# A change to a kernel

A Trainium2 kernel in Tile. Each change is traced through the code before it is run; then its result is given, and at the end why.

## The inputs

From the reference program:

~~~python
D_MODEL = 1024
BATCH = 1
SEQ = 1024
DEPTH = 1
GRID_W = 64
N_Q_HEADS = 8
N_KV_HEADS = 2
HEAD_DIM = 64
ATTN_WIDTH = N_Q_HEADS * HEAD_DIM
KV_WIDTH = N_KV_HEADS * HEAD_DIM
Q_BLOCK = 128
ROPE_THETA = 10000.0
DN_HEADS = 8
DN_HEAD_DIM = 64
DN_WIDTH = DN_HEADS * DN_HEAD_DIM
CONV_WIDTH = 5
CHUNK = 64
N_BRANCHES = 2
N_EXPERTS = 16
CAPACITY_FACTOR = 2
D_EXPERT = 1024
EPS = 1e-6
IN_SPLITS = (ATTN_WIDTH, KV_WIDTH, KV_WIDTH, DN_WIDTH, DN_WIDTH, DN_WIDTH, DN_WIDTH, 2 * DN_HEADS, 2 * DN_HEADS, N_BRANCHES * D_MODEL)
D_IN = sum(IN_SPLITS)
kernel_name = "hybrid_gqa_gdn_ec_moe_block"
_drawn_inputs = setup_inputs
def setup_inputs(seed: int = 0) -> dict:
    key = jax.random.key(seed)
    ks = jax.random.split(key, 24)
    f32 = jnp.float32
    def nrm(k, shape, fan_in):
        return jax.random.normal(k, shape, f32) * (fan_in ** -0.5)
    def gain(k, shape):
        return 1.0 + 0.02 * jax.random.normal(k, shape, f32)
    dt = jnp.exp(jax.random.uniform(ks[11], (DEPTH, 2, DN_HEADS), f32, np.log(1e-3), np.log(1e-1)))
    return {
        'x': jax.random.normal(ks[0], (BATCH, SEQ, D_MODEL), f32),
        'c': jax.random.normal(ks[1], (BATCH, D_MODEL), f32),
        'w_ada': nrm(ks[2], (DEPTH, D_MODEL, 6 * D_MODEL), D_MODEL),
        'b_ada': 0.01 * jax.random.normal(ks[3], (DEPTH, 6 * D_MODEL), f32),
        'norm1_w': gain(ks[4], (DEPTH, D_MODEL)),
        'w_in': nrm(ks[5], (DEPTH, D_MODEL, D_IN), D_MODEL),
        'q_norm_w': gain(ks[6], (DEPTH, HEAD_DIM)),
        'k_norm_w': gain(ks[7], (DEPTH, HEAD_DIM)),
        'conv_w': nrm(ks[8], (DEPTH, CONV_WIDTH, 3 * DN_WIDTH), CONV_WIDTH),
        'a_log': jnp.log(jax.random.uniform(ks[9], (DEPTH, 2, DN_HEADS), f32, 1.0, 16.0)),
        'dt_bias': dt + jnp.log(-jnp.expm1(-dt)),
        'dn_norm_w': gain(ks[10], (DEPTH, DN_HEAD_DIM)),
        'w_attn_up': nrm(ks[12], (DEPTH, ATTN_WIDTH, D_MODEL), ATTN_WIDTH),
        'w_dn_up': nrm(ks[13], (DEPTH, DN_WIDTH, D_MODEL), DN_WIDTH),
        'w_o': nrm(ks[14], (DEPTH, D_MODEL, D_MODEL), D_MODEL),
        'norm2_w': gain(ks[15], (DEPTH, D_MODEL)),
        'w_router': nrm(ks[16], (DEPTH, D_MODEL, N_EXPERTS), D_MODEL),
        'w_gate': nrm(ks[17], (DEPTH, N_EXPERTS, D_MODEL, D_EXPERT), D_MODEL),
        'w_up': nrm(ks[18], (DEPTH, N_EXPERTS, D_MODEL, D_EXPERT), D_MODEL),
        'w_down': nrm(ks[19], (DEPTH, N_EXPERTS, D_EXPERT, D_MODEL), D_EXPERT),
    }
def setup_inputs(seed=0):
    import zlib
    import numpy as np
    out = dict(_drawn_inputs(seed))
    spreads = {}
    factors = {'b_ada': 3.378,
     'norm1_w': 3.487,
     'q_norm_w': 8.0,
     'k_norm_w': 8.0,
     'dn_norm_w': 5.019,
     'norm2_w': 2.842}
    for name, (base, spread) in spreads.items():
        noise = np.random.default_rng([zlib.crc32(name.encode()), seed]).standard_normal(out[name].shape)
        drawn = base * np.exp(spread * noise) if base else spread * noise
        out[name] = __import__('jax').numpy.asarray(drawn.astype(out[name].dtype))
    for name, factor in factors.items():
        out[name] = (out[name] * factor).astype(out[name].dtype)
    return out
~~~

## The kernel

This version passes the check below. Parts that the changes do not touch are left out, as marked.

~~~python
from contextlib import ExitStack
import numpy as np
import concourse.bass as bass
import concourse.tile as tile
from concourse import mybir
F = mybir.dt.float32
R = mybir.dt.float32r
I32 = mybir.dt.int32
U32 = mybir.dt.uint32
BF = mybir.dt.bfloat16
AF = mybir.ActivationFunctionType
OP = mybir.AluOpType
AX = mybir.AxisListType
PSUM = bass.MemoryType.PSUM
DRAM = bass.MemoryType.DRAM
D = 1024
S = 1024
NT = 8
C_Q, C_K, C_V, C_DQ, C_DK, C_DV, C_DZ, C_BA, C_G = 0, 512, 640, 768, 1280, 1792, 2304, 2816, 2848
EPS = 1e-6
NEXP = 16
CAP = 128
INV = 8
NGA = 5
QKV = 0, 2, 4
DLY = 3
# ... lines 27 to 33 stand in the diff
PLACE = {4: (0, 0), 5: (0, 64), 6: (1, 0), 7: (0, 0)}
JOINS = 5, 7
RING = ['wraw', 'wraw', 'wh', 'wh', 'wl', 'g7', 'g8', 'g3', 'g4', 'g5', 'g6', 'g17', 'g18', 'g12', 'g11', 'g9', 'g10', 'g13', 'e0', 'e1', 'e2', 'hTh4', 'hTh5', 'g1', 'g2', 'g14', 'g15', 'wl', 'g16', 'hTl5', 'g0']
SETS = [('hTh0', 'hTl0'), ('hTh1', 'hTl1'), ('hTh2', 'hTl2'), ('hTh3', 'hTl3')]
EARLY = {1: 4, 2: 3, 5: 4}
FIRST = ((C_BA, 32), (C_DK, 128), (C_DV, 128))
# ... lines 40 to 42 left out
    same = (a // 64) == (b // 64)
# ... lines 44 to 72 left out
class K:
# ... lines 74 to 77 left out
    def pool(self, st, name, bufs=1, space=None, side=None):
        kw = dict(name=name, bufs=bufs)
        if space is not None:
            kw["space"] = space
        if side is not None:
            kw["side"] = side
        if space is not DRAM:
            kw["reuse_waits"] = "tile"
        return st.enter_context(self.tc.tile_pool(**kw))
# ... lines 87 to 97 left out
        for _ in range(3):
# ... lines 99 to 114 left out
    def split(self, pool, src, shape, tag, bufs=None):
        nc = self.nc
        hi = pool.tile(shape, R, name=tag + "h", tag=tag + "h", bufs=bufs)
        lo = pool.tile(shape, R, name=tag + "l", tag=tag + "l", bufs=bufs)
# ... lines 119 to 123 left out
    def setup(self):
# ... lines 125 to 133 left out
        self.ones = cp.tile([128, 128], F, name="ones")
        nc.vector.memset(self.ones, 1.0)
        self.one = cp.tile([128, 1], R, name="one")
        nc.scalar.copy(self.one, self.ones[:, 0:1])
        i = self.i
        rows = cp.tile([128, 128], F, name="rows")
# ... lines 140 to 146 left out
        self.rows = rows
    def start(self):
        nc, i = self.nc, self.i
        with ExitStack() as st:
            pp = self.pa
            xp = self.pool(st, "xload", bufs=3)
            wp = self.pool(st, "adaw", bufs=3)
# ... lines 154 to 160 left out
            for k in range(8):
                wt = wp.tile([128, 2, 8, 128], F, name="wt", bufs=3)
                for s in range(2):
                    c0 = s * D + k * 128
# ... lines 165 to 172 left out
            prow = pp.tile([128, 128], F, name="tr", bufs=2)
# ... lines 174 to 177 left out
            cs = self.cp.tile([128, 8], F, name="cs")
# ... lines 179 to 197 left out
                    pt = pp.tile([128, 4, 128], F, name="tr", bufs=2)
# ... lines 199 to 201 left out
            pj = [self.pair(), self.pair(), [pp.tile([128, 512], F, name="dn", bufs=2) for _ in range(2)]]
            self.hTh, self.hTl = [], []
            def mods(k):
                wt = wts[k]
                acc = wp.tile([128, 2, 128], F, name="acc", bufs=2)
                nc.vector.tensor_scalar(acc, wt[:, :, 0], cs[:, 0:1], None, op0=OP.mult)
                for kk in range(1, 7):
                    nc.vector.scalar_tensor_tensor(acc, wt[:, :, kk], cs[:, kk:kk + 1], acc, op0=OP.mult, op1=OP.add)
                pm = pp.tile([128, 2], F, name="tr", bufs=2)
                for s in range(2):
                    nc.tensor.matmul(pm[:, s:s + 1], wt[:, s, 7], cs[:, 7:8], start=True, stop=False,
                                     skip_group_check=True)
                    nc.tensor.matmul(pm[:, s:s + 1], acc[:, s], self.ones[:, 0:1], start=False, stop=True,
                                     skip_group_check=True)
                mod = sp.tile([128, 2], F, name="mod", bufs=8)
                nc.vector.tensor_add(mod, pm, colt[:, 16 + k:32:8])
                g1 = sp.tile([128, 1], F, name="g1", bufs=8)
                nc.vector.scalar_tensor_tensor(g1, mod[:, 1:2], 1.0, colt[:, 8 + k:9 + k], op0=OP.add, op1=OP.mult)
                return mod, g1
            m = [mods(k) for k in range(2)]
            for k in range(8):
                mod, g1 = m[k]
                hi = self.hp.tile([128, S], R, name=f"hTh{k}")
                lo = self.hp.tile([128, S], R, name=f"hTl{k}")
                nc.scalar.activation(hi, xt[:, k], AF.Identity, bias=mod[:, 0:1], scale=g1)
                h = xp.tile([128, S], F, name="x", bufs=8)
                nc.scalar.activation(h, xt[:, k], AF.Identity, bias=mod[:, 0:1], scale=g1)
                nc.vector.tensor_sub(lo, h, hi.bitcast(F))
                self.hTh.append(hi)
                self.hTl.append(lo)
                if k + 2 < 8:
                    m.append(mods(k + 2))
                for (wh, wl, n), ps in zip(first, pj):
                    self.proj_k(ps, wh, wl, n, k)
            return pj
    def proj_load(self, col, n=128, pool=None, queue=None):
        nc = self.nc
        pool = pool or self.wp
        raw = pool.tile([128, 8, n], F, name="wraw", bufs=2)
        (queue or nc.gpsimd).dma_start(raw[:, :, :n], self.i["w_in"][0, :, col:col + n].rearrange("(k p) c -> p k c", p=128))
        wh = pool.tile([128, 8, n], R, name="wh", bufs=2)
# ... lines 243 to 248 stand in the diff
            for q in range(2):
                self.nc.tensor.matmul(ps[q][:n], w[:, k, :n], x[k][:, q * 512:(q + 1) * 512],
                                      start=(k == 0 and w is wh and x is self.hTh), stop=(k == 7 and w is wl))
    def proj_ahead(self, col):
        self.ahead[col] = self.proj_load(col)
    def proj(self, col, n=128):
        wh, wl = self.ahead.pop(col, None) or self.proj_load(col, n)
        ps = self.pair()
        for k in range(8):
            self.proj_k(ps, wh, wl, n, k)
        return ps
    def dn_group(self, kind, p, ps=None):
        nc, sp = self.nc, self.ap
        col = {"q": C_DQ, "k": C_DK, "v": C_DV}[kind] + p * 128
        g = {"q": 0, "k": 4, "v": 8}[kind] + p
        ps = ps or self.proj(col)
# ... lines 265 to 271 left out
        for t in range(1, 5):
            nc.vector.scalar_tensor_tensor(y, xc[:, t:t + S], w(t), y, op0=OP.mult, op1=OP.add)
        th = sp.tile([128, S], F, name="th", bufs=1)
        nc.scalar.activation(th, y, AF.Tanh, scale=0.5)
        nc.vector.scalar_tensor_tensor(y, th, 1.0, y, op0=OP.add, op1=OP.mult)
        if kind != "v":
            yv = y.rearrange("p (n x c) -> p n x c", x=2, c=64)
            kv = self.kq[p].rearrange("p (n x) s c -> p n x s c", x=2)
            for x in range(2):
                pos = x if kind == "k" else 1 - x
                nc.scalar.copy(kv[:, :, x, pos, :], yv[:, :, x, :])
# ... lines 283 to 286 left out
            pt = self.pa.tile([128, 4, 128], F, name="tr", bufs=2)
# ... lines 288 to 308 left out
        if kind == "k":
# ... lines 310 to 312 left out
            vs = sp.tile([128, 16], F, name="vs", bufs=4)
            nc.vector.scalar_tensor_tensor(vs, r, 0.5, sk, op0=OP.mult, op1=OP.mult)
            self.vs[p] = vs
    def dn_gates(self, ps):
# ... lines 317 to 320 left out
        pt = self.pa.tile([128, NT, 32], F, name="tr", bufs=2)
# ... lines 322 to 354 left out
        gs = self.fp.tile([128, 2, NT, 2, 8], R, name="gs", tag="y", bufs=2)
# ... lines 356 to 360 left out
        eg = sp.tile([128, NT, 2, 16], F, name="eg", tag="sq", bufs=1)
# ... lines 362 to 365 left out
            pe = self.pa.tile([128, NT, 2, 8], F, name="tr", bufs=2)
# ... lines 367 to 370 left out
            pg = self.pa.tile([128, NT, 2, 4], F, name="tr", bufs=2)
# ... lines 372 to 377 left out
        pd = self.pa.tile([128, NT, 2, 8], F, name="tr", bufs=2)
# ... lines 379 to 386 left out
        for d, turn in ((0, lambda a: a), (1, rev1)):
            nc.scalar.copy(gls[:, :, d * 4:d * 4 + 4], turn(gl[:, :, d * 4:d * 4 + 4]))
        egs = self.ab.tile([128, 2, 16, 8], F, name="egs")
        ev = eg.rearrange("p j x e -> p (j x) e")
        for x in range(2):
            for s in range(2):
                lo, hi = (slice(64 * y, 64 * y + 64) for y in ((x + s) % 2, (1 - x + s) % 2))
                nc.scalar.copy(egs[lo, s, x::2, :], ev[lo, x::2, 0:8])
                nc.scalar.copy(egs[hi, s, x::2, :], rev1(ev[hi, 1 - x::2, 8:16]))
        self.egs, self.gls, self.dk = egs, gls, dk
    def dn_scalars(self):
# ... lines 398 to 411 left out
        for x in range(2):
            rows = slice(64 * x, 64 * x + 64)
# ... lines 414 to 426 left out
    def dn_tile(self, j):
        nc, sp = self.nc, self.ap
        pgs = [self.pa.tile([128, 2, 4, 64], F, name="dn", bufs=2) for _ in range(2)]
        for h in range(8):
            p, hp = divmod(h, 2)
            hb = 64 * hp
            for x in range(2):
                kk = self.kq[p][hb:hb + 64, 2 * j + x, x, :]
                qq = self.kq[p][hb:hb + 64, 2 * j + x, 1 - x, :]
                for s, rhs in enumerate((kk, qq)):
                    nc.tensor.matmul(pgs[hp][64 * x:64 * x + 64, s, p, :], kk, rhs, start=True, stop=True,
                                     skip_group_check=True)
        nat = lambda t: t.rearrange("p (q e c) -> p e q c", e=2, c=64)
        for d in range(2):
            inc = (self.LE, self.GE)[d][:, None, 0:64].to_broadcast([128, 8, 64])
            pD = self.pa.tile([128, 512], F, name="tr", bufs=2)
# ... lines 443 to 449 left out
            at = sp.tile([128, 512], F, name="at", bufs=2)
# ... lines 451 to 457 left out
            for x in range(2):
                n = 2 * j + x
                rows = lambda b, e: nn[64 * x + 32 * b:64 * x + 32 * b + 32].rearrange(
# ... lines 461 to 468 left out
    def dn_invert(self, pool, parts):
        nc = self.nc
        nbs, ws, tmps = self.nb, [], []
        for d in range(2):
# ... lines 473 to 477 left out
            ws.append(w)
            tmps.append(pool.tile([128, 2, 32, 32], F, name=f"wtmp{d}"))
        total, cost = sum(q * (32 - q) + 60 for q in range(1, 32)), 0
        for q in range(1, 32):
            sub = []
            with self.tc.manual_schedule(engines={mybir.EngineType.DVE}):
                for d, (nb, w, tmp) in enumerate(zip(nbs, ws, tmps)):
                    j = 32 - q if d == 0 else q - 1
                    rows = slice(0, j) if d == 0 else slice(j + 1, 32)
                    cols = slice(j, 32) if d == 0 else slice(0, j + 1)
                    shp = [128, 2, rows.stop - rows.start, cols.stop - cols.start]
                    t = tmp[:, :, rows, cols]
                    nc.vector.tensor_mul(t, nb[:, :, rows, j:j + 1].to_broadcast(shp),
                                         w[:, :, j:j + 1, cols].to_broadcast(shp))
                    sub.append((w[:, :, rows, cols], t))
# ... lines 493 to 495 left out
            if cost >= total / parts:
                cost -= total / parts
                yield
        for d in range(2):
            nc.sync.dma_start(self.w_d[d], ws[d].rearrange("p b s c -> p (b s c)"))
            nc.scalar.copy(tmps[d][:, 0], ws[d][:, d].rearrange("p s c -> p c s"))
            nc.scalar.dma_start(self.wt_d[d], tmps[d][:, 0].rearrange("p c s -> p (c s)"))
# ... lines 503 to 509 stand in the diff
        self.pt = self.misc.tile([128, 8, 32], F, name="pt")
        t = u("g2", (128, 2, 8, 64), name="W")
        self.W = [t[:, x] for x in range(2)]
        nc.gpsimd.memset(t, 0.0)
        self.Ot = [u(f"g{3 + k}", (128, 2, 512), name="O") for k in range(4)]
        self.kv = [u(f"g{7 + k}", (128, 2, 512), name="kv") for k in range(2)]
        self.sa = u("g9", (128, 2, 8, 64), name="sa")
        self.kqs = [u(f"g{10 + d}", (128, 2, 4, 128), name="kqs") for d in range(2)]
        t = [u(f"g{12 + k}", (128, 2, 8, 64), name="st") for k in range(4)]
        self.X, self.tq, self.mw2 = t[0][:, 0], t[0][:, 1], t[1][:, 0].rearrange("p h c -> p (h c)")
        self.va, self.vb, self.sg = t[1][:, 1], t[2][:, 0], t[2][:, 1]
# ... lines 521 to 527 stand in the diff
    def scan_load(self, t):
        nc = self.nc
        w = self.W[t % 2]
        nf, at, kv = self.nf, self.sa[:, t % 2], self.kv[t % 2]
        kq, quads = [], []
        ns = (t, 15 - t)
        for d, n in enumerate(ns):
            x = n % 2
            src = self.w_d[d].rearrange("(n h) (b s c) -> n b s h c", h=8, b=2, s=32)
            nsrc = self.n_d[d, n].rearrange("h s c -> s h c")
            for b in range(2):
                nc.sync.dma_start(w[64 * x + 32 * b:64 * x + 32 * b + 32, :, b * 32:b * 32 + 32], src[n, b])
            f, o = slice(64 * x + 32 * d, 64 * x + 32 * d + 32), slice(64 * x + 32 - 32 * d, 64 * x + 64 - 32 * d)
            nc.sync.dma_start(nf[f], nsrc)
            nc.sync.dma_start(self.wt[f], self.wt_d[d].rearrange("(n h) (c s) -> n c h s", h=8, s=32)[n])
            quads.append((f, o, slice(32 * d, 32 * d + 32), slice(32 - 32 * d, 64 - 32 * d)))
        for d, n in enumerate(ns):
            r = slice(64 * (n % 2), 64 * (n % 2) + 64)
            k = self.kqs[d][:, t % 2]
            nc.sync.dma_start(k, self.kq_d[n])
            kq.append(k)
            nc.sync.dma_start(kv[r], self.kv_d[n // 2, r])
            nc.sync.dma_start(at[r].rearrange("p h c -> p (h c)"), self.a_d[d, n // 2, r])
        return w, at, kv, kq, nf, quads
    def scan_merge(self, ops):
        nc = self.nc
        w, nf, quads = ops[0], ops[4], ops[5]
        wt, pt = self.wt, self.pt
        pq = self.pa.tile([128, 8, 32], F, name="tr", bufs=2)
        for h in range(8):
            for f, o, cf, co in quads:
                nc.tensor.matmul(pq[o, h], nf[f, h], wt[f, h], start=True, stop=True, skip_group_check=True)
        for f, o, cf, co in quads:
            nc.scalar.activation(pt[o], pq[o], AF.Copy, scale=-1.0)
        yield
        pr = self.pa.tile([128, 8, 32], F, name="tr", bufs=2)
        for h in range(8):
            for f, o, cf, co in quads:
                nc.tensor.matmul(pr[f, h], pt[o, h], w[o, h, co], start=True, stop=True, skip_group_check=True)
        for f, o, cf, co in quads:
            nc.scalar.copy(w[f, :, co], pr[f])
    def scan_step(self, t, ops):
        nc = self.nc
        w, at, kv, kq = ops[:4]
        ns = (t, 15 - t)
        rs = [slice(64 * (n % 2), 64 * (n % 2) + 64) for n in ns]
        os = [slice(64 - 64 * (n % 2), 128 - 64 * (n % 2)) for n in ns]
        x = self.X
        tq = self.tq
# ... lines 577 to 585 stand in the diff
        nc.vector.tensor_mul(tq, pk[1], eg(1))
        ot = self.O(min(t, 15 - t))
        if t > 7:
            nc.vector.tensor_add(tq, tq, ot)
        yield
        pv = self.pa.tile([128, 8, 64], F, name="dn", bufs=2)
        for h in range(8):
            for r in rs:
                nc.tensor.matmul(pv[r, h], w[r, h], x[r, h], start=True, stop=True, skip_group_check=True)
        va = self.va
        vb = self.vb
        bs = lambda s: self.bs[:, t, s, :].unsqueeze(2).to_broadcast([128, 8, 64])
# ... lines 598 to 600 left out
        yield
        if t < 15:
            sg = self.sg
            nc.vector.tensor_mul(sg, self.Sc, self.gls[:, t].unsqueeze(2).to_broadcast([128, 8, 64]))
            pu = [self.pa.tile([128, 4, 64], F, name=n, bufs=2) for n in ("dn", "tr")]
            for h in range(8):
                hr = slice(64 * (h % 2), 64 * (h % 2) + 64)
                for d, r in enumerate(rs):
                    nc.tensor.matmul(pu[d][hr, h // 2], kv[r, 0, h * 64:h * 64 + 64], vb[r, h],
# ... lines 610 to 618 stand in the diff
                nc.tensor.matmul(po[os[d], h], at[rs[d], h], va[rs[d], h], start=True, stop=True,
                                 skip_group_check=True)
        nc.vector.tensor_add(ot, tq, po)
    def scan_post(self, m):
        nc = self.nc
        o = self.O(m)
        sq, pool = self.osq, self.misc
        zt = self.zt.rearrange("p (g t) -> p g t", g=4)
        ns = sorted((m, 15 - m), key=lambda n: 1 - n % 2)
        for b, n in enumerate(ns):
# ... lines 629 to 634 stand in the diff
        nc.vector.tensor_scalar(ss, ss, 1.0 / 64, None, op0=OP.mult)
        nc.vector.scalar_tensor_tensor(v, self.ssqs[:, m], 64 * EPS, ss, op0=OP.mult, op1=OP.add)
        r = self.rsqrt(pool, v, 8, "ro")
        on = self.on
        nc.vector.tensor_mul(on, o, r.unsqueeze(2).to_broadcast([128, 8, 64]))
        yield
        pt = self.pa.tile([128, 4, 128], F, name="tr", bufs=2)
        for p in range(4):
            self.transpose(pt[:, p], on[:, 2 * p:2 * p + 2].rearrange("p h c -> p (h c)"))
        dn = self.dnf.rearrange("p (g t) -> p g t", g=4)
        nc.vector.scalar_tensor_tensor(dn, pt, self.colt[:, 92:93], zt, op0=OP.mult, op1=OP.mult)
        for b, n in enumerate(ns):
            nc.sync.dma_start(self.dn_d[:, :, n * 64:n * 64 + 64].rearrange("g p t -> p g t"),
                              dn[:, :, 64 * b:64 * b + 64])
    def rope_weights(self):
        nc, i = self.nc, self.i
        self.rw = self.misc.tile([128, 2, 2, 64], F, name="rw")
        for m, nm in enumerate("qk"):
            w = i[nm + "_norm_w"]
            nc.sync.dma_start(self.rw[:, m, 0], w.to_broadcast([128, 64]))
            wv = w.rearrange("o (a s f) -> o a s f", a=2, s=2)
            tv = self.rw[:, m, 1].rearrange("p (a s f) -> p a s f", a=2, s=2)
            for s in range(2):
                nc.sync.dma_start(tv[:, :, s], wv[:, :, 1 - s].to_broadcast([128, 2, 16]))
        nc.vector.tensor_scalar(self.rw[:, 0], self.rw[:, 0], 0.125, None, op0=OP.mult)
    def attn_prep(self, j, wk, psp):
        nc = self.nc
        sl = slice(j * 128, (j + 1) * 128)
        raw = wk.tile([128, 6, 128], F, name="qraw", bufs=1)
        nc.sync.dma_start(raw, self.qkv_d[:, :, sl].rearrange("g p t -> p g t"))
        rp = wk.tile([128, 2, 64], F, name="rp", bufs=1)
        nc.sync.dma_start(rp.rearrange("p a c -> p (a c)"), self.rope_d[:, j * 128:(j + 1) * 128])
        yield
        tab = wk.tile([128, 2, 2, 64], F, name="tab", bufs=1)
        for m in range(2):
            nc.gpsimd.tensor_mul(tab[:, m], rp, self.rw[:, m])
        pq = psp.tile([128, 512], F, name="tr", bufs=2)
        for g in range(4):
            self.transpose(pq[:, g * 128:(g + 1) * 128], raw[:, g])
        pk = psp.tile([128, 256], F, name="tr", bufs=2)
# ... lines 675 to 692 stand in the diff
            sv = tab[:, m, 1].rearrange("p (a s f) -> p a s f", a=2, s=2)
# ... lines 694 to 712 stand in the diff
            for h in range(4):
                src = hl[:, b * 4 + h].rearrange("p s c -> p (s c)") if b < 2 else \
                    kk[:, h // 2, h % 2].rearrange("p t c -> p (t c)")
                self.transpose(pt[:, h], src)
            t = wk.tile([128, 4, 128], R, name="qst", bufs=2)
# ... lines 718 to 720 left out
    def attn_load(self, bp):
        nc = self.nc
        self.kT = [bp.tile([128, 2, S], R, name=f"kT{a}") for a in range(2)]
        self.qTs = [bp.tile([128, 512], R, name=f"qT{n}") for n in range(2)]
        self.vS = bp.tile([128, NT, 2, 128], R, name="vS")
        self.rv = self.misc.tile([128, 8, NT], F, name="rv")
        nc.sync.dma_start(self.kT[0].bitcast(F), self.kT_d[0:2].rearrange("h p t -> p h t"))
        for n in range(2):
            nc.sync.dma_start(self.qTs[n].bitcast(F), self.qT_d[0, :, n * 512:(n + 1) * 512])
        nc.sync.dma_start(self.vS.bitcast(F), self.vS_d.rearrange("j p (a c) -> p j a c", a=2))
        nc.sync.dma_start(self.kT[1].bitcast(F), self.kT_d[2:4].rearrange("h p t -> p h t"))
    def attn_setup(self):
        self.aP = [self.unit(g, (128, 2, 512), R, name="aP") for g in ("g17", "g18", "g12")]
# ... lines 734 to 736 left out
    def attn_sums(self, g):
# ... lines 738 to 741 left out
        ps = self.pa.tile([128, 512], F, name="dn", bufs=2)
# ... lines 743 to 746 left out
        hi, lo = self.hTh[4 + g], self.hTl[4 + g]
        eng = nc.gpsimd if g < 3 else nc.vector
        for q in range(2):
            qs = slice(q * 512, (q + 1) * 512)
# ... lines 751 to 757 left out
    def attn_scores(self, h, half, i):
# ... lines 759 to 763 left out
        ps = self.pa.tile([128, 2, 512], F, name="pj", bufs=2)
        for s in range(2):
            for kh in range(2):
                nc.tensor.matmul(ps[:, kh], qT[:, i * 128:(i + 1) * 128],
                                 self.kT[a][:, s, kh * 512:(kh + 1) * 512], start=(s == 0), stop=(s == 1),
                                 skip_group_check=True)
        m = self.misc.tile([128, 1], F, name="am", bufs=4)
        ps = ps.rearrange("p a k -> p (a k)")
        nc.vector.reduce_max(m, ps, axis=AX.X, negate=True)
        p = self.unit(("wraw", "wraw", "wh", "wh", "wl", "wl", "g7", "g8")[half * 4 + i], name="ap")
        nc.scalar.activation(p, ps, AF.Exp, bias=m, scale=1.0, accum_out=self.rv[:, h, half * 4 + i:half * 4 + i + 1])
        return p
    def attn_values(self, h, half, ps4, c, po):
        nc = self.nc
        pt = self.pa.tile([128, 4, 128], F, name=PT[c % len(PT)], bufs=2)
# ... lines 779 to 785 left out
        yield
# ... lines 787 to 789 left out
    def attn_out(self, h, half, po):
        b = 64 * (h % 2)
        r, o = slice(b, b + 64), slice(64 - b, 128 - b)
        q = slice(half * 512, (half + 1) * 512)
        t = self.ans[h // 2 % 2]
        self.nc.scalar.copy(t[r, q], po[o])
        self.nc.vector.tensor_add(t[r, q], t[r, q], po[r])
    def mod_tiles(self, mw, macc):
        self.mw, self.macc = mw, macc
    def mods(self, g0, g1):
# ... lines 800 to 805 stand in the diff
            row, q = divmod(g, 2)
            return row, slice(q * 512, (q + 1) * 512), 2 * D + row * D + q * 512
        g, k = divmod(n - DLY, 8)
        if k == 7 and g >= g0:
# ... lines 810 to 820 stand in the diff
            nc.sync.dma_start(self.mod_d[row:row + 1, qs], mb)
        if n < 8 * g1:
            g, k = divmod(n, 8)
            c0 = place(g)[2]
            w, acc = self.mw[n % len(self.mw)], self.macc[:, g % 2]
            nc.sync.dma_start(w, i["w_ada"][0, k * 128:(k + 1) * 128, c0:c0 + 512])
            if k:
# ... lines 828 to 901 stand in the diff
        with ExitStack() as stm:
            self.ab = self.pool(self.root, "ab")
            dnp = self.pool(stm, "dn_d", space=DRAM)
            self.kq_d = dnp.tile([16, 128, 4, 128], F, name="kq_d")
            self.kv_d = dnp.tile([NT, 128, 2, 512], F, name="kv_d")
            self.qT_d = dnp.tile([8, 128, S], F, name="qT_d")
            self.kT_d = dnp.tile([4, 128, S], F, name="kT_d")
            self.vS_d = dnp.tile([NT, 128, 256], F, name="vS_d")
            self.rv_d = dnp.tile([8, S], F, name="rv_d")
            self.mod_d = dnp.tile([4, D], F, name="mod_d")
# ... lines 912 to 924 left out
            self.hp = self.pool(self.root, "hT", side="right")
            self.wp = self.pool(self.root, "win", side="right")
            self.pa = self.pool(self.root, "pa", space=PSUM)
            self.ahead = {}
            self.lo = nc.vector
            first = self.start()
            self.fp = self.pool(self.root, "fill")
# ... lines 932 to 934 left out
            self.mod_tiles([nbp.tile([128, 512], F, name=f"mw{n}") for n in range(MWB)],
                           nbp.tile([128, 2, 512], F, name="macc"))
            mods = self.mods(0, MODG)
# ... lines 938 to 940 left out
            with ExitStack() as st2:
                self.ap = self.pool(st2, "dnprep", side="right")
                self.kq = [self.ap.tile([128, 16, 2, 64], F, name=f"kq{p}") for p in range(4)]
# ... lines 944 to 950 left out
                for p in range(4):
                    for kind in "kvq":
                        self.dn_group(kind, p, {("k", 0): first[1], ("v", 0): first[2]}.get((kind, p)))
                        mod(MODS[0])
# ... lines 955 to 965 left out
            with ExitStack() as st2:
                fills = [(self.qkv_group, C_Q, g) for g in range(3, 6)]
                fills += [(self.gate_group, C_G, g) for g in range(NGA)]
                iv = self.pool(st2, "invert", side="right")
                inv = self.dn_invert(iv, INV)
                for n, (f, c, g) in enumerate(fills):
# ... lines 972 to 975 left out
                    next(inv, None)
                    mod(MODS[1])
                for _ in inv:
                    pass
                mod(1000)
                self.lo = nc.vector
            stn.close()
            self.G = self.pool(self.root, "G")
            self.misc = self.pool(self.root, "misc")
            sta = ExitStack()
            ak = self.pool(sta, "aprep", side="right")
            self.scan_setup()
# ... lines 988 to 994 stand in the diff
            self.naP = 0
            self.attn_setup()
            for u in range(16):
                po = self.pa.tile([128, 512], F, name="tr", bufs=2)
                nxt, vals = [], []
                for i in range(4):
                    for c in (2 * i, 2 * i + 1):
                        if u < 15 and c % 2 == 0:
                            nxt.append(self.attn_scores((u + 1) // 2, (u + 1) % 2, i))
                        vals.append(self.attn_values(u // 2, u % 2, ps4, c, po))
                        next(vals[-1])
                        if len(vals) > 2:
                            next(vals.pop(0), None)
                    if i == 2 and u and u % 4 == 0:
                        self.attn_sums(u // 4 - 1)
                while vals:
                    next(vals.pop(0), None)
                self.attn_out(u // 2, u % 2, po)
                ps4 = nxt
# ... lines 1014 to 1016 left out
            sta.close()
            self.merge()
    def dn_split(self, g):
        nc = self.nc
        hi, lo = self.hTh[g], self.hTl[g]
        for q in range(2):
            qs = slice(q * 512, (q + 1) * 512)
            t = self.dnx[:, q]
            nc.sync.dma_start(t, self.dn_d[g, :, qs])
            nc.scalar.copy(hi[:, qs], t)
            nc.gpsimd.tensor_sub(lo[:, qs], t, hi[:, qs].bitcast(F))
    def qkv_group(self, g):
        nc = self.nc
        ps = self.proj(C_Q + g * 128)
        for q in range(2):
            t = self.fp.tile([128, 512], F, name="y", bufs=2)
            nc.scalar.copy(t, ps[q])
            nc.scalar.dma_start(self.qkv_d[g, :, q * 512:(q + 1) * 512], t)
    def dz_group(self, g):
        nc = self.nc
        ps = self.proj(C_DZ + g * 128)
        for q in range(2):
            th = self.fp.tile([128, 512], F, name="y", bufs=2)
            nc.scalar.activation(th, ps[q], AF.Tanh, scale=0.5)
            nc.vector.scalar_tensor_tensor(th, th, 1.0, ps[q], op0=OP.add, op1=OP.mult)
            nc.sync.dma_start(self.dz_d[g, :, q * 512:(q + 1) * 512], th)
    def late_fill(self):
        nc = self.nc
        late = [(C_DZ, self.dz_d, g) for g in range(4)] + [(C_G, self.gate_d, g) for g in range(NGA, 16)]
        w = self.proj_load(late[0][0] + late[0][2] * 128)
# ... lines 1047 to 1057 stand in the diff
                                         start=(k == 0 and a is wh and x is self.hTh), stop=(k == 7 and a is wl))
                        yield
            for q in range(2):
                th = self.fp.tile([128, 512], F, name="y", bufs=2)
                nc.scalar.activation(th, ps[q], AF.Tanh, scale=0.5)
                if c == C_DZ:
                    nc.vector.scalar_tensor_tensor(th, th, 1.0, ps[q], op0=OP.add, op1=OP.mult)
                (nc.sync if c == C_DZ else nc.scalar).dma_start(dst[g, :, q * 512:(q + 1) * 512], th)
    def gate_group(self, g):
        nc = self.nc
        ps = self.proj(C_G + g * 128)
        for q in range(2):
            th = self.fp.tile([128, 512], F, name="y", bufs=2)
            nc.scalar.activation(th, ps[q], AF.Tanh, scale=0.5)
            nc.scalar.dma_start(self.gate_d[g, :, q * 512:(q + 1) * 512], th)
    def merge(self):
        nc, i, u = self.nc, self.i, self.unit
        self.ring, self.sets, self.split_ahead, self.nsplit = [], [], [], 0
        raws = [u(g, (128, 2, 4, 128), name="uraw") for g in ("g1", "g2")]
        ths = [u(g, (128, 2, 512), name="uth") for g in ("g16", "g0")]
        uws = [u(g, (128, 2, 4, 128), R, name="uw") for g in ("g14", "g15")]
        self.choice_setup()
        self.m = [[u(g, (128, 2, 512), name="m") for g in gs]
                  for gs in (("g3", "g4", "g5", "g6"), ("g17", "g18", "g12", "g11"))]
        wor = [u(g, name="wor") for g in ("wraw", "wraw", "wh", "wh", "wl", "wl", "g7", "g8")]
        self.hi = self.hTh[0:4] + self.hTl[0:4]
        self.lo_ = [u(g, dt=R, name="wol") for g in ("g9", "g10", "g13", "e0", "e1", "e2")] + self.hTh[4:6]
        order = [(1, 0)] + [t for g in range(1, 8) for t in ((1, g), (0, g - 1))] + [(0, 7)]
        for n, (x, g) in enumerate(order):
            raw = raws[n // 2 % 2][:, n % 2]
            src = i["w_dn_up"] if x else i["w_attn_up"]
            nc.sync.dma_start(raw, src[0, :, g * 128:(g + 1) * 128].rearrange("(k p) c -> p k c", p=128))
            wh, wl = (uws[n % 2][:, y] for y in range(2))
            nc.scalar.copy(wh, raw)
            nc.vector.tensor_sub(wl, raw, wh.bitcast(F))
            hi, lo = (t[0:4] if x else t[4:8] for t in (self.hTh, self.hTl))
            pss = self.pair()
            for q, ps in enumerate(pss):
                qs = slice(q * 512, (q + 1) * 512)
# ... lines 1097 to 1122 left out
    def w_o(self):
        nc, i, u, wk = self.nc, self.i, self.unit, self.ep
        self.mhl = [[u(g, (128, 8, 128), R, name="mhl") for g in gs] for gs in (("g1", "g2"), ("g14", "g15"))]
        for ps, _ in self.wo_tile(0):
# ... lines 1127 to 1133 left out
        for t, row in ((sh2, 1), (g2, 2), (self.gt2, 3)):
# ... lines 1135 to 1140 left out
        rows = wk.tile([24, 128], F, name="rrows", bufs=1)
        for r, src in enumerate((self.mod_d[1:2], self.mod_d[2:3], i["norm2_w"])):
            nc.sync.dma_start(rows[r * 8:r * 8 + 8], src.rearrange("o (k p) -> (o k) p", p=128))
        pc = self.pa.tile([128, 128], F, name="tr", bufs=2)
# ... lines 1145 to 1148 left out
        pr = self.pa.tile([128, NEXP], F, name="tr", bufs=2)
# ... lines 1150 to 1177 left out
    def wo_tile(self, j):
# ... lines 1179 to 1185 left out
        pq = self.pair()
        steps = [(k, qs) for k in range(8) for qs in ((0, 1),)] if j < 7 else [(k, (q,)) for q in range(2) for k in range(8)]
        for s, (k, qs) in enumerate(steps):
# ... lines 1189 to 1193 left out
    def wo_post(self, j, pq, g2, sh2, wr, rc, wk):
# ... lines 1195 to 1198 left out
        for q in range(2):
            qs = slice(q * 512, (q + 1) * 512)
            nc.vector.tensor_add(x[:, qs], x[:, qs], pq[q])
            pt = self.pa.tile([128, 4, 128], F, name="dn", bufs=2)
# ... lines 1203 to 1213 left out
        pl = self.pa.tile([128, NEXP], F, name="tr", bufs=2)
# ... lines 1215 to 1220 left out
        s = wk.tile([128, 1], F, name="rs", bufs=2)
# ... lines 1222 to 1224 left out
        pa = self.pa.tile([128, 128], F, name="tr", bufs=2)
# ... lines 1226 to 1243 left out
    def choice_setup(self):
# ... lines 1245 to 1253 left out
        self.slot = cp.tile([128, NT, NEXP], F, name="slot")
# ... lines 1255 to 1289 left out
    def sort_tile(self, t, pool, n):
# ... lines 1291 to 1293 left out
        src = self.sc[:n + 32, t]
# ... lines 1295 to 1315 left out
        x, _ = self.sort_tile(0, pool, NEXP)
# ... lines 1317 to 1334 left out
        pt = self.pa.tile([128, NEXP], F, name="tr", bufs=2)
# ... lines 1336 to 1340 left out
        pn = self.pa.tile([128, NEXP], F, name="tr", bufs=2)
        for j in range(NT):
            nc.tensor.matmul(pn, self.tri[:, 1], m[:, j, 0], start=(j == 0), stop=(j == NT - 1))
        pp = self.pa.tile([128, NT, 2, NEXP], F, name="dn", bufs=2)
# ... lines 1345 to 1366 left out
        pt = self.pa.tile([128, 4, 128], F, name="dn", bufs=2)
# ... lines 1368 to 1382 left out
        raw = self.unit(place, name="er")
# ... lines 1384 to 1391 left out
        raw, (hi, lo) = self.ring[n].rearrange("p (k c) -> p k c", k=2), self.sets[n % len(SETS)]
# ... lines 1393 to 1402 left out
        def weights(after=None):
# ... lines 1404 to 1408 left out
            pt = self.pa.tile([128, 4, 128], F, name="dn", bufs=2)
# ... lines 1410 to 1447 left out
            py = [self.pa.tile([128, 512], F, name="tr", bufs=2) for _ in range(2)]
# ... lines 1449 to 1474 left out
def kernel(**inputs):
# ... lines 1476 to 1484 left out
    for name, a in zip(("masks", "rope"), shape_constants()):
        arrays[f"const_{name}_dram"] = a
        consts.append(nc.dram_tensor(f"const_{name}_dram", a.shape, F, kind="ExternalInput").ap())
# ... lines 1488 to 1492 left out
~~~

## The check

Each version is built for the chip and then run in the instruction-level simulator with its race detector on. The run must end, and the outputs must be finite and agree with the reference within bounds. A version can fail by a data race, a semaphore race, a deadlock, NaN or inf, wrong values, a read of memory that it has not written, or a refusal by the build. The simulator fills memory that was never written with NaN and refuses most reads of bytes that still belong to an earlier tile. Tile gives a tile its slot at its first write; tiles of one tag take their slots in the order in which the code first writes them, while other ready work may be reordered; a deadlock over slots is found when the kernel is built.

## Change 1, to the kernel above

~~~diff
--- before.py
+++ after.py
@@ -27,7 +27,7 @@
 MWB = 3
 MODG = 5
 MODS = 2, 2, 2
-FILL = 12, 10, 8, 8, 48
+FILL = 8, 10, 10, 10, 48
 END = 6, 6, 6, 6
 POSTS = 0.2, 0.5
 PT = "dn", "tr", "dn"
@@ -243,6 +243,16 @@
         wl = pool.tile([128, 8, n], R, name="wl", bufs=2)
         nc.scalar.copy(wh[:, :, :n], raw[:, :, :n])
         self.lo.tensor_sub(wl[:, :, :n], raw[:, :, :n], wh[:, :, :n].bitcast(F))
+        return wh, wl
+    def raw_load(self, col):
+        raw = self.wp.tile([128, 8, 128], F, name="wraw", bufs=2)
+        self.nc.gpsimd.dma_start(raw, self.i["w_in"][0, :, col:col + 128].rearrange("(k p) c -> p k c", p=128))
+        return raw
+    def raw_split(self, raw):
+        wh = self.wp.tile([128, 8, 128], R, name="wh", bufs=2)
+        wl = self.wp.tile([128, 8, 128], R, name="wl", bufs=2)
+        self.nc.scalar.copy(wh, raw)
+        self.lo.tensor_sub(wl, raw, wh.bitcast(F))
         return wh, wl
     def proj_k(self, ps, wh, wl, n, k):
         for w, x in ((wh, self.hTh), (wh, self.hTl), (wl, self.hTh)):
@@ -503,7 +513,7 @@
         yield
     def scan_setup(self):
         nc, u = self.nc, self.unit
-        self.St = u("g0", (128, 2, 4, 128), name="St")
+        self.mb = u("g0", (128, 2, 512), name="mb")[0:1, 0]
         t = u("g1", name="Sc")
         self.Sc = t[:, 0:512].rearrange("p (h c) -> p h c", c=64)
         self.nf, self.wt = (t[:, x:x + 256].rearrange("p (h c) -> p h c", c=32) for x in (512, 768))
@@ -521,7 +531,6 @@
         self.osq, self.on = t[3][:, 0], t[3][:, 1]
         t = u("g16", (128, 2, 512), name="dz")
         self.dnf, self.zt = t[:, 0], t[:, 1]
-        nc.vector.memset(self.St, 0.0)
         nc.vector.memset(self.Sc, 0.0)
     def O(self, s):
         return self.Ot[s // 2][:, s % 2].rearrange("p (h c) -> p h c", c=64)
@@ -577,9 +586,11 @@
         pk = [self.pa.tile([128, 8, 64], F, name="dn", bufs=2) for _ in range(2)]
         for y, rows in zip(pk, (rs, os)):
             for p in range(4):
-                for d, r in enumerate(rows):
-                    nc.tensor.matmul(y[r, 2 * p:2 * p + 2, :].rearrange("p h c -> p (h c)"), kq[d][:, p, r],
-                                     self.St[:, d, p, :], start=True, stop=True, skip_group_check=True)
+                for turn in ((0, 1), (1, 0)):
+                    for d, hp in enumerate(turn):
+                        hr, r = slice(64 * hp, 64 * hp + 64), rows[d]
+                        nc.tensor.matmul(y[r, 2 * p + hp], kq[d][hr, p, r], self.Sc[hr, d * 4 + p],
+                                         start=True, stop=True, skip_group_check=True)
         eg = lambda s: self.egs[:, s, t].unsqueeze(2).to_broadcast([128, 8, 64])
         nc.vector.tensor_mul(x, pk[0], eg(0))
         nc.vector.tensor_sub(x, kv[:, 1].rearrange("p (h c) -> p h c", c=64), x)
@@ -610,9 +621,6 @@
                                      start=True, stop=True, skip_group_check=True)
             for d in range(2):
                 nc.vector.tensor_add(self.Sc[:, d * 4:d * 4 + 4], sg[:, d * 4:d * 4 + 4], pu[d])
-                for hp in range(2):
-                    hr = slice(64 * hp, 64 * hp + 64)
-                    nc.scalar.copy(self.St[hr, d, :, hr], self.Sc[hr, d * 4:d * 4 + 4])
         po = self.pa.tile([128, 8, 64], F, name="dn", bufs=2)
         for h in range(8):
             for d in range(2):
@@ -629,6 +637,7 @@
             nc.sync.dma_start(zt[:, :, 64 * b:64 * b + 64],
                               self.dz_d[:, :, n * 64:n * 64 + 64].rearrange("g p t -> p g t"))
         nc.scalar.activation(sq, o, AF.Square)
+        yield
         ss = pool.tile([128, 8], F, name="oss", bufs=2)
         nc.vector.tensor_reduce(ss, sq, axis=AX.X, op=OP.add)
         v = pool.tile([128, 8], F, name="ov", bufs=2)
@@ -675,18 +684,28 @@
         for g in range(2):
             self.transpose(pk[:, g * 128:(g + 1) * 128], raw[:, 4 + g])
         sq = wk.tile([128, 640], F, name="asq", bufs=1)
+        xq = wk.tile([128, 8, 64], F, name="xnq", bufs=1)
+        xk = wk.tile([128, 2, 64], F, name="xnk", bufs=1)
+        vv = pk[:, 128:256].rearrange("p (a c) -> p a c", c=64)
+        vs = wk.tile([128, 2, 2, 64], R, name="vst", bufs=1)
+        nc.scalar.copy(xq.rearrange("p h c -> p (h c)"), pq)
         nc.scalar.activation(sq[:, 0:512], pq, AF.Square)
+        nc.scalar.copy(vs[:, :, 0], vv)
+        nc.scalar.copy(xk.rearrange("p h c -> p (h c)"), pk[:, 0:128])
         nc.scalar.activation(sq[:, 512:640], pk[:, 0:128], AF.Square)
+        nc.vector.tensor_sub(vs[:, :, 1], vv, vs[:, :, 0].bitcast(F))
+        nc.sync.dma_start(self.vS_d[j], vs.rearrange("p a s c -> p (a s c)").bitcast(F))
+        yield
         ss = wk.tile([128, 10], F, name="ass", bufs=2)
         nc.vector.tensor_reduce(ss, sq.rearrange("p (h c) -> p h c", c=64), axis=AX.X, op=OP.add)
         nc.vector.tensor_scalar(ss, ss, 1.0 / 64, EPS, op0=OP.mult, op1=OP.add)
         r = self.rsqrt(wk, ss, 10, "ra")
+        yield
         rot = sq.rearrange("p (h c) -> p h c", c=64)
-        for nm, src, h0, nh in (("q", pq, 0, 8), ("k", pk, 8, 2)):
+        turned = []
+        for nm, xn, h0, nh in (("q", xq, 0, 8), ("k", xk, 8, 2)):
             m = 0 if nm == "q" else 1
-            xn = wk.tile([128, nh, 64], F, name="xn" + nm, bufs=1)
-            nc.vector.tensor_mul(xn, src[:, 0:nh * 64].rearrange("p (h c) -> p h c", c=64),
-                                 r[:, h0:h0 + nh].unsqueeze(2).to_broadcast([128, nh, 64]))
+            nc.vector.tensor_mul(xn, xn, r[:, h0:h0 + nh].unsqueeze(2).to_broadcast([128, nh, 64]))
             t2 = wk.tile([128, nh, 64], F, name="t2" + nm, bufs=1)
             xv = xn.rearrange("p h (a s f) -> p h a s f", a=2, s=2)
             tv = t2.rearrange("p h (a s f) -> p h a s f", a=2, s=2)
@@ -694,19 +713,18 @@
             for s in range(2):
                 nc.vector.tensor_mul(tv[:, :, :, s], xv[:, :, :, 1 - s],
                                      sv[:, None, :, s].to_broadcast([128, nh, 2, 16]))
+            turned.append((m, xn, t2, h0, nh))
+        yield
+        for m, xn, t2, h0, nh in turned:
             nc.vector.tensor_mul(xn, xn, tab[:, m, 0:1, :].to_broadcast([128, nh, 64]))
             nc.vector.tensor_add(rot[:, h0:h0 + nh], xn, t2)
         hl = wk.tile([128, 10, 2, 64], F, name="hl", bufs=1)
         nc.scalar.copy(hl[:, :, 0].bitcast(R), rot)
+        yield
         nc.vector.tensor_sub(hl[:, :, 1], rot, hl[:, :, 0])
         kk = wk.tile([128, 2, 2, 2, 64], F, name="kk", bufs=1)
-        nc.gpsimd.tensor_copy(kk[:, :, :, 0], hl[:, 8:10])
-        nc.gpsimd.tensor_copy(kk[:, :, :, 1], hl[:, 8:10])
-        vv = pk[:, 128:256].rearrange("p (a c) -> p a c", c=64)
-        vs = wk.tile([128, 2, 2, 64], R, name="vst", bufs=1)
-        nc.scalar.copy(vs[:, :, 0], vv)
-        nc.vector.tensor_sub(vs[:, :, 1], vv, vs[:, :, 0].bitcast(F))
-        nc.sync.dma_start(self.vS_d[j], vs.rearrange("p a s c -> p (a s c)").bitcast(F))
+        for c in range(2):
+            nc.scalar.copy(kk[:, :, :, c], hl[:, 8:10])
         for b in range(3):
             yield
             pt = psp.tile([128, 4, 128], F, name="tr", bufs=2)
@@ -800,6 +818,44 @@
         for n in range(8 * g0, 8 * g1 + DLY):
             self.mod_step(n, g0, g1)
             yield True
+    def mod_place(self, g):
+        row, q = divmod(g, 2)
+        return row, slice(q * 512, (q + 1) * 512), 2 * D + row * D + q * 512
+    def mods_late(self, g0, g1):
+        nc, i = self.nc, self.i
+        done = None
+        for n0 in range(8 * g0, 8 * g1, len(self.mw)):
+            ns = range(n0, min(n0 + len(self.mw), 8 * g1))
+            for n in ns:
+                g, k = divmod(n, 8)
+                c0 = self.mod_place(g)[2]
+                nc.sync.dma_start(self.mw[n - n0], i["w_ada"][0, k * 128:(k + 1) * 128, c0:c0 + 512])
+                if k == 7:
+                    nc.sync.dma_start(self.mb, i["b_ada"][:, c0:c0 + 512])
+            yield True
+            if done is not None:
+                self.mod_sum(done)
+                done = None
+            for n in ns:
+                yield True
+                g, k = divmod(n, 8)
+                acc = self.macc[:, g % 2]
+                if k:
+                    nc.vector.scalar_tensor_tensor(acc, self.mw[n - n0], self.cs[:, k:k + 1], acc, op0=OP.mult, op1=OP.add)
+                else:
+                    nc.vector.tensor_scalar(acc, self.mw[n - n0], self.cs[:, 0:1], None, op0=OP.mult)
+                if k == 7:
+                    done = g
+            yield True
+        if done is not None:
+            self.mod_sum(done)
+    def mod_sum(self, g):
+        nc = self.nc
+        row, qs, _ = self.mod_place(g)
+        ps = self.pa.tile([128, 512], F, name="tr", bufs=2)
+        nc.tensor.matmul(ps[0:1], self.ones[:, 0:1], self.macc[:, g % 2], start=True, stop=True)
+        nc.vector.tensor_add(self.mb, self.mb, ps[0:1])
+        nc.sync.dma_start(self.mod_d[row:row + 1, qs], self.mb)
     def mod_step(self, n, g0, g1):
         nc, i = self.nc, self.i
         def place(g):
@@ -810,11 +866,7 @@
             row, qs, c0 = place(g)
             ps = self.pa.tile([128, 512], F, name="tr", bufs=2)
             acc = self.macc[:, g % 2]
-            hi, lo = (self.fp.tile([128, 512], R, name="y", bufs=2) for _ in range(2))
-            nc.scalar.copy(hi, acc)
-            nc.gpsimd.tensor_sub(lo, acc, hi.bitcast(F))
-            for s, t in enumerate((hi, lo)):
-                nc.tensor.matmul(ps[0:1], self.one, t, start=(s == 0), stop=(s == 1))
+            nc.tensor.matmul(ps[0:1], self.ones[:, 0:1], acc, start=True, stop=True)
             mb = self.fp.tile([128, 512], F, name="y", bufs=2)[0:1]
             nc.sync.dma_start(mb, i["b_ada"][:, c0:c0 + 512])
             nc.vector.tensor_add(mb, mb, ps[0:1])
@@ -828,74 +880,58 @@
                 nc.vector.scalar_tensor_tensor(acc, w, self.cs[:, k:k + 1], acc, op0=OP.mult, op1=OP.add)
             else:
                 nc.vector.tensor_scalar(acc, w, self.cs[:, 0:1], None, op0=OP.mult)
-    @staticmethod
-    def in_turn(gs):
-        for g in gs:
-            yield from g
-            yield
     def scan(self, late, ak, sta):
         behind = []
         def fill(n):
             for _ in range(n):
                 next(late, None)
-        def some(n):
-            for _ in range(n):
-                if behind:
-                    g = behind.pop(0)
-                    if next(g, 0) is None:
-                        behind.append(g)
-        def begin(g):
-            if next(g, 0) is None:
-                behind.append(g)
-        cur = iter(())
-        ops = self.scan_load(0)
-        prep = self.attn_prep(0, ak, self.pa)
-        next(prep)
-        fill(FILL[4])
-        for _ in self.scan_merge(ops):
-            fill(6)
-        for t in range(16):
-            nxt = self.scan_load(t + 1) if t < 15 else None
-            step = self.scan_step(t, ops)
-            next(step)
-            merge = self.scan_merge(nxt) if nxt else iter(())
-            for _ in cur:
-                pass
-            if prep:
-                cur = prep
-                begin(prep)
-            prep = self.attn_prep(t + 1, ak, self.pa) if t < 7 else None
-            if prep:
-                next(prep)
-            fill(FILL[0])
-            next(merge, None)
-            next(step)
-            fill(FILL[1])
-            some(1)
-            next(step, None)
-            next(merge, None)
-            fill(FILL[2])
-            some(1)
-            fill(FILL[3])
-            if t > 7:
-                begin(self.scan_post(15 - t))
-            some(2)
-            if t == 8:
-                while behind:
-                    some(1)
-                sta.close()
-                self.attn_load(self.pool(sta, "attn", side="right"))
-            ops = nxt
-            for _ in range(MODS[2]):
-                next(self.more, None)
+        def slot():
+            for g in behind[:]:
+                if next(g, 0) == 0:
+                    behind.remove(g)
+        ET = mybir.EngineType
+        with self.tc.manual_schedule(engines={ET.DVE, ET.PE, ET.Activation, ET.SP}):
+            ops = self.scan_load(0)
+            behind.append(self.attn_prep(0, ak, self.pa))
+            slot()
+            fill(FILL[4])
+            for _ in self.scan_merge(ops):
+                fill(6)
+            for t in range(16):
+                nxt = self.scan_load(t + 1) if t < 15 else None
+                step = self.scan_step(t, ops)
+                merge = self.scan_merge(nxt) if nxt else iter(())
+                next(step)
+                slot()
+                fill(FILL[0])
+                next(merge, None)
+                next(step)
+                slot()
+                fill(FILL[1])
+                next(step, None)
+                next(merge, None)
+                if t > 7:
+                    behind.append(self.scan_post(15 - t))
+                slot()
+                fill(FILL[2])
+                slot()
+                fill(FILL[3])
+                if t < 7:
+                    behind.append(self.attn_prep(t + 1, ak, self.pa))
+                elif t == 7:
+                    behind.append(self.mods_late(MODG, 8))
+                slot()
+                if t == 8:
+                    sta.close()
+                    self.attn_load(self.pool(sta, "attn", side="right"))
+                ops = nxt
+            while behind:
+                slot()
         ps4 = []
         for i in range(4):
             fill(END[i])
             ps4.append(self.attn_scores(0, 0, i))
-            some(1)
         fill(10000)
-        while behind:
-            some(1)
         return ps4
     def mixer(self):
         nc, i = self.nc, self.i
@@ -988,7 +1024,6 @@
             self.rope_weights()
             t = self.unit("g17", (128, 2, 512), name="mw")
             self.mod_tiles([t[:, 0], t[:, 1], self.mw2], self.unit("g18", (128, 2, 512), name="macc"))
-            self.more = self.mods(MODG, 8)
             late = self.late_fill()
             next(late)
             ps4 = self.scan(late, ak, sta)
@@ -1047,11 +1082,13 @@
         for n, (c, dst, g) in enumerate(late):
             wh, wl = w
             if n + 1 < len(late):
-                w = self.proj_load(late[n + 1][0] + late[n + 1][2] * 128)
+                raw = self.raw_load(late[n + 1][0] + late[n + 1][2] * 128)
             if n == 0:
                 yield
             ps = self.pair()
             for k in range(8):
+                if k == 4 and n + 1 < len(late):
+                    w = self.raw_split(raw)
                 for a, x in ((wh, self.hTh), (wh, self.hTl), (wl, self.hTh)):
                     for q in range(2):
                         nc.tensor.matmul(ps[q], a[:, k], x[k][:, q * 512:(q + 1) * 512],
~~~

### Trace

1. The diff, hunk by hunk.
- `FILL`: 8, 10, 10, 10, 48.
- `raw_load`, `raw_split`: `proj_load` in two halves, tags `wraw`, `wh`, `wl`, two slots each.
- `scan_setup`: `St` and its memset go; unit `g0` holds `mb`, one partition.
- `scan_step`: the `pk` matmuls become 64-row products on `self.Sc`, PSUM tag `dn`; the copies into `St` go.
- `scan_post`: one more `yield`.
- `attn_prep`: `pq`, `pk` copied at once to `xq`, `xk`, `vs`; three more yields; `kk` written by ScalarE.
- New `mod_place`, `mods_late`, `mod_sum`: `mw`, `macc`, `mb`, tag `tr`, `mod_d`.
- `mod_step`: one fp32 matmul replaces the split pair.
- `scan`: rewritten inside `manual_schedule` for DVE, PE, ACT, SP; `slot()` steps every pending generator.
- `self.more` removed; `late_fill` splits weights at `k == 4`.

2. Values of the new `pk` matmuls. The old `St[hr, d, :, hr]` was block diagonal, so output head `2p+hp` contracted only rows `hr` of `kq` with `Sc[hr, d*4+p]`. The new line `matmul(y[r, 2 * p + hp], kq[d][hr, p, r], self.Sc[hr, d * 4 + p])` forms that product: [64,64] by [64,64], both operands starting at `64*hp`, both fp32. `Sc` is written by its memset before `t = 0`. The arithmetic is unchanged.

3. PSUM placement of those matmuls. Each `y` is `[128, 8, 64]` fp32: 512 × 4 = 2048 bytes, one bank. The row tile is the operands' start partition `64*hp`; the column tile is `r.start`. At `t = 0`, `ns = (0, 15)`, `rs = [0:64, 64:128]`. For `y = pk[0]`, `p = 0`:
- turn (0,1), d=0, hp=0: row tile 0, partitions 0:64, columns 0:64.
- d=1, hp=1: row tile 64, partitions 64:128, columns 64:128.
- turn (1,0), d=0, hp=1: row tile 64, partitions 0:64, columns 64:128.
- d=1, hp=0: row tile 0, partitions 64:128, columns 0:64.
- p=1, first: row tile 0, partitions 0:64, columns 128:192.

The first and third write quadrants 0 and 1 of one bank from row tiles 0 and 64. The second and fourth do the same on quadrants 2 and 3. At `t = 7`, `ns = (7, 8)` swaps the halves, and `t = 15` likewise; the pairing stays. `pk[1]` repeats it with `os`.

4. Does anything keep the first and third apart? The Trainium skill, "PSUM — Partial Sum Buffer", states that different row tiles may not access one bank at the same time, that software must synchronise them, and that two writes from different row tiles into one bank and quadrant were measured to raise the collision error. The Trainium skill, "TensorE: Matmul & The Clock Gate", states that matmuls start and end in program order, but that those on distinct row groups run concurrently, starting about 4 ns apart. One 64-column matmul between the pair therefore does not make the first finish. The columns are disjoint, so no data dependency joins them; Tile gives two TensorE instructions queue order only, and `manual_schedule` fixes order without adding a wait. No printed line closes this.

5. Is the pattern really new? The old matmuls used `kq[d][:, p, r]`, all 128 rows, one row tile. In `dn_tile`, row tile `hb` selects its own tile `pgs[hp]`; `pu[d]` takes row tile `rs[d]` into its own tile. In `pv[r, h]` and `po[os[d], h]` two row tiles share a bank, but each keeps its own partition half, so no quadrant sees both. The new lines are the only printed ones where both row tiles reach the same quadrant. This is a bank conflict, first at `t = 0`, `p = 0`.

6. Lifetime of the `attn_prep` tiles against `sta.close()`. Segments: loads, the `pq`/`pk` block, reduce, `t2`, `hl` high, `kk`, three transposes: nine `next` calls and a tenth to finish. Each trip has five `slot()` calls. `attn_prep(7)` is appended at `t = 6`: 1 call there, 5 at `t = 7`, calls 7 to 10 at `t = 8` slots one to four. It is done before the close after slot five. The comparison `next(g, 0) == 0` is false for `None` and `True`, true only on exhaustion.

7. Overlap of consecutive preps on single-slot tags. Prep j makes call 6 in the last slot of trip j, just ahead of call 1 of prep j+1. Calls 7 to 9 of prep j (reading `hl`, `kk`) pair with calls 2 to 4 of prep j+1, which write `tab`, `asq`, `xq`, `xk`, `vst`, `t2`. The last read of old `asq` is `tensor_sub(hl[:, :, 1], rot, ...)` in call 6, earlier. New `hl` is written at call 5, after old call 9. Prep 0 starts one slot earlier still. No slot cycle appears.

8. Tag `tr`, two slots, under fixed order. `pq` and `pk` fill both, and every reader now stands before the next `yield`. `pq`/`pr` of `scan_merge`, `pu[1]`, the `pt` of `scan_post` and `ps` of `mod_sum` are read in their own segments. The reader of the prep's `pt` lies in left-out lines 718 to 720.

9. `mods_late(5, 8)`: `n0 = 40, 43, …, 61`, eight batches of three. `mb` loads at n = 47 (batch 46), 55 (batch 55), 63 (batch 61). `mod_sum(5)` runs in batch 49, `mod_sum(6)` in batch 58, `mod_sum(7)` after the loop; each precedes the next `mb` load. `macc[:, 1]` of g=5 is summed before n = 56 overwrites it. Yields: 8 × 5 = 40; calls: 1 at `t = 7` plus 40, so call 41 finishes it at `t = 15`. Places: g=5 gives row 2, column 4608; g=7 gives row 3, 5632 to 6144, inside `6 * D`. `mod_sum` runs [128,1] by [128,512], fp32, one bank.

10. `scan_post` now takes three calls, slots three to five of its trip, so `osq`, `on`, `zt` are free by the next. `dz_d` groups: 96+ yields short of nothing, since 48 matmul yields per group × 4 = 192, and 48 + 38 per trip passes 192 during `t = 3`, well before `t = 8`.

11. `late_fill`: `wh` of group n+1 takes the slot of group n−1, whose matmuls are all earlier. `raw_load` stays on GpSimd with the same pattern. Fifteen groups need 720 yields; 48 + 6 + 608 = 662 fall inside the block. `attn_scores` later takes `wraw`, `wraw`, `wh`, `wh` through `unit`, whose lines are left out; the last `raw_split` comes near yield 648, before them.

12. Weighing. Steps 6 to 11 show no cycle, stale read or bad index in the printed lines; `sta.close()` inside `manual_schedule` rests on builder behaviour not printed. The unordered row-tile writes of steps 3 and 4 are present on every schedule and are met at the first scan step. The forecast is a PSUM bank conflict in `pk[0]`.

Verdict before the run: it fails with a data race (chance of passing: 27 in 100).

### Result

The version failed with a data race.

~~~text
PsumBankConflict: PSUM bank conflict (core 0): PE WRITE(dn_3714) and the earlier PE WRITE(dn_3714) both use PSUM bank 6, partitions 0-31, and nothing orders them: the earlier instruction is PE instruction #1745 and engine PE is only synchronized with PE instructions through #1722. PSUM collision: two Tensor Engine matmuls from different row tiles (stationary operands at SBUF partitions 0 and 64, tiling mode 64x64) write the same PSUM bank quadrant (partitions 0-63 and 0-63) without ordering. The PE array runs different row tiles of one tiling mode concurrently; on trn2 this is NRT error 1004 (PSUM_COLLISION) at 4 or more fp32 columns per matmul and silently wrong sums at 1-2 columns.
Prior Instruction I-3716 :  PE Matmult wait:S[DMAHW4_49]>=464 out=[dt.float32@dn_3714_set:[[512, 64], [1, 64]]] in=[dt.float32@Sc_3535_set:[[1024, 64], [1, 64]], dt.float32@kqs_3546_set:[[1024, 64], [1, 64]]] start_tensor_calc=True stop_tensor_calc=True tile_size=(64, 64) tile_position=(0, 0) 
Current Instruction I-3718 :  PE Matmult out=[dt.float32@dn_3714_set+64:[[512, 64], [1, 64]]] in=[dt.float32@Sc_3535_set+65536:[[1024, 64], [1, 64]], dt.float32@kqs_3546_set+65536:[[1024, 64], [1, 64]]] start_tensor_calc=True stop_tensor_calc=True tile_size=(64, 64) tile_position=(64, 0) 
~~~

## Trying a fix

Steps 3 and 4 found this: `dn_3714` is `pk[0]`, and I-3716 and I-3718 are the first and third products, row tiles 0 and 64, columns 0:64 and 64:128 of bank 6. Each row tile needs its own `dn` tile, as `pgs[hp]` does.

~~~diff
--- before.py
+++ after.py
@@ -584,16 +584,18 @@
         x = self.X
         tq = self.tq
-        pk = [self.pa.tile([128, 8, 64], F, name="dn", bufs=2) for _ in range(2)]
-        for y, rows in zip(pk, (rs, os)):
+        pk = [self.pa.tile([128, 2, 4, 64], F, name="dn", bufs=2) for _ in range(2)]
+        for s, rows in enumerate((rs, os)):
             for p in range(4):
                 for turn in ((0, 1), (1, 0)):
                     for d, hp in enumerate(turn):
                         hr, r = slice(64 * hp, 64 * hp + 64), rows[d]
-                        nc.tensor.matmul(y[r, 2 * p + hp], kq[d][hr, p, r], self.Sc[hr, d * 4 + p],
+                        nc.tensor.matmul(pk[hp][r, s, p], kq[d][hr, p, r], self.Sc[hr, d * 4 + p],
                                          start=True, stop=True, skip_group_check=True)
         eg = lambda s: self.egs[:, s, t].unsqueeze(2).to_broadcast([128, 8, 64])
-        nc.vector.tensor_mul(x, pk[0], eg(0))
+        for s, y in enumerate((x, tq)):
+            for hp in range(2):
+                nc.vector.tensor_mul(y[:, hp::2], pk[hp][:, s],
+                                     self.egs[:, s, t, hp::2].unsqueeze(2).to_broadcast([128, 4, 64]))
         nc.vector.tensor_sub(x, kv[:, 1].rearrange("p (h c) -> p h c", c=64), x)
-        nc.vector.tensor_mul(tq, pk[1], eg(1))
         ot = self.O(min(t, 15 - t))
         if t > 7:
~~~

Row tile 0 now writes only `pk[0]` and row tile 64 only `pk[1]`, two live tiles in two banks. Each still takes 2 × 4 × 64 × 4 = 2048 bytes, and both slots were already held together. Both are read before the next `yield`, so `pv` finds a slot. The new risks are the stepped head views and the paired first writes, both small. A later fault of the rewritten `scan`, which this one hid, weighs more. Chance of passing: 76 in 100.

The patched version passed the check.

The run confirms the cause and the patch, on the simulator only; the patched version was not run on a chip. The patch cures the fault and keeps the 64-row products on `self.Sc`. It gives up some overlap: `pk[0]` now also takes products of the `os` pass, so the first multiply into `x` follows both passes. The old `eg` line stays, without a printed use. No other printed place needs mending.

## Why change 1 failed

The rule that decides the case: two matmuls from different row tiles of one tiling mode must not write one PSUM bank quadrant with only queue order between them. The message states it, and the Trainium skill, "PSUM — Partial Sum Buffer", agrees. These products write 64 columns each, so a chip would be harmed too. Before the change `kq[d][:, p, r]` spanned all 128 rows, a single row tile, and that protected these lines.

The trace in hindsight. The forecast before the run was right. Steps 3 and 4 decided it.

Step 1 is false in "three more yields": the diff adds four to `attn_prep`. Step 6 is off by one in "a tenth to finish": the printed lines hold eight yields, so the ninth call runs the last transposes and ends the generator, and `attn_prep(7)` is done in slot three of `t = 8`, still before the close. Step 7 is false in "Prep 0 starts one slot earlier still": like every prep it makes call 1 in the slot just before its own trip and call 6 in that trip's last slot. None of these slips touches the verdict.

Steps 8 and 11 rested on left-out lines. The patched version keeps `sta.close()` inside `manual_schedule`, so the build accepts it.

To carry over. When a full-height matmul is split into 64-row products, list each product's row tile, PSUM bank and output partitions, and check that two row tiles of one tiling mode never write the same bank quadrant with only queue order between them. Disjoint columns do not separate them.
